# A change to a kernel

A Trainium2 kernel in raw Bass for eight cores. Each change is traced through the code before it is run; then its result is given, and at the end why.

## The inputs

From the reference program:

~~~python
D_MODEL = 1024
BATCH = 16
SEQ = 2048
DEPTH = 2
MEM_LEN = 256
N_MIXERS = 2
N_RET_LAYERS = (DEPTH + 1) // 2
N_CONV_LAYERS = DEPTH // 2
MIX_WIDTH = 2 * D_MODEL
XATTN_HEADS = 4
XATTN_WIDTH = MIX_WIDTH // 4
XATTN_HEAD_DIM = XATTN_WIDTH // XATTN_HEADS
BRANCH_WIDTH = MIX_WIDTH - XATTN_WIDTH
RET_HEADS = 8
RET_QK_DIM = D_MODEL // RET_HEADS
RET_V_DIM = BRANCH_WIDTH // RET_HEADS
CHUNK = 128
CONV_WIDTH = 31
ROPE_BASE = 10000.0
EPS = 1e-6
RET_IN_WIDTH = 2 * D_MODEL + BRANCH_WIDTH + XATTN_WIDTH + MIX_WIDTH
CONV_IN_WIDTH = 2 * BRANCH_WIDTH + XATTN_WIDTH + MIX_WIDTH
def setup_inputs(seed: int = 0) -> dict:
    key = jax.random.key(seed)
    ks = jax.random.split(key, 20)
    f32 = jnp.float32
    nrm = lambda k, shape, scale: jax.random.normal(k, shape, f32) * scale
    x = jax.random.normal(ks[0], (BATCH, SEQ, D_MODEL), f32)
    mem = jax.random.normal(ks[1], (BATCH, MEM_LEN, D_MODEL), f32)
    offset = jax.random.randint(ks[2], (BATCH, 1), 0, 1024, dtype=jnp.int32)
    positions = offset + jnp.arange(SEQ, dtype=jnp.int32)[None, :]
    return {
        "x": x,
        "mem": mem,
        "positions": positions,
        "mem_norm_g": 1.0 + nrm(ks[3], (D_MODEL,), 0.02),
        "w_mem_kv": nrm(ks[4], (D_MODEL, 2 * XATTN_WIDTH), D_MODEL ** -0.5),
        "norm_pre_g": 1.0 + nrm(ks[5], (DEPTH, D_MODEL), 0.02),
        "norm_post_g": 1.0 + nrm(ks[6], (DEPTH, D_MODEL), 0.02),
        "ret_w_in": nrm(ks[7], (N_RET_LAYERS, D_MODEL, RET_IN_WIDTH), D_MODEL ** -0.5),
        "ret_w_out": nrm(ks[8], (N_RET_LAYERS, MIX_WIDTH, D_MODEL), MIX_WIDTH ** -0.5),
        "conv_w_in": nrm(ks[9], (N_CONV_LAYERS, D_MODEL, CONV_IN_WIDTH), D_MODEL ** -0.5),
        "conv_dw_w": nrm(ks[10], (N_CONV_LAYERS, CONV_WIDTH, BRANCH_WIDTH), CONV_WIDTH ** -0.5),
        "conv_dw_b": nrm(ks[11], (N_CONV_LAYERS, BRANCH_WIDTH), 0.02),
        "conv_ln_g": 1.0 + nrm(ks[12], (N_CONV_LAYERS, BRANCH_WIDTH), 0.02),
        "conv_ln_b": nrm(ks[13], (N_CONV_LAYERS, BRANCH_WIDTH), 0.02),
        "conv_w_out": nrm(ks[14], (N_CONV_LAYERS, MIX_WIDTH, D_MODEL), MIX_WIDTH ** -0.5),
    }
~~~

## The kernel

This version passes the check below. Parts that the changes do not touch are left out, as marked.

~~~python
import math
import numpy as np
from contextlib import ExitStack
import concourse.bass as bass
import concourse.mybir as mybir
from concourse.bass_utils import run_bass_kernel_spmd
F32 = mybir.dt.float32
BF16 = mybir.dt.bfloat16
I32 = mybir.dt.int32
AF = mybir.ActivationFunctionType
ALU = mybir.AluOpType
AX = mybir.AxisListType
D = 1024
MEM = 256
EPS = 1e-6
NH = 8
DV = 192
BW = 1536
CW = 31
NCH = 4
T = NCH * 128
RET_IN = 6144
CONV_IN = 5632
KB = 1024
RW = T + 28
MAGIC = 12582912.0
TWO_PI = 2.0 * math.pi
L0_ORDER = list(range(12))
L1_ORDER = [0, 3, 1, 4, 2, 5, 6, 7, 8, 9, 10]
# ... lines 30 to 37 left out
    def up(self, name, key):
        self.total[name] = self.total.get(name, 0) + 1
        self.now[name, key] = self.total[name]
    def at(self, name, key):
        return 1 if self.known is None else self.known[name, key]
    def full(self, key):
        return (0, 1) if self.known is None else self.known_banks[key][:2]
    def empty(self, key):
        return (0, 1) if self.known is None else self.known_banks[key][2:]
# ... lines 47 to 59 left out
    mask = causal[:, None, :] * (g ** -128.0)[None, :, None]
    c["c_mask"] = mask.astype(np.float32)
    xi = g[:, None] ** (idx[None, :] + 1.0)
    c["c_xi"] = np.ascontiguousarray(np.broadcast_to(xi[None], (128, NH, 128))).astype(np.float32)
    zs = (g[None, :] ** (127.0 - idx[:, None])) * (128.0 ** -0.5)
# ... lines 65 to 74 left out
def emit(nc, N, nseq, seqlen):
    ngs = seqlen // T
    ng = nseq * ngs
    ntok = nseq * seqlen
    ncht = ntok // 128
    consts, cdec = make_consts()
    def din(name, shape, dt=F32):
        return nc.dram_tensor(name, list(shape), dt, kind="ExternalInput").ap()
    x_d = din("x", [ntok, D])
    mem_d = din("mem", [nseq * MEM, D])
    pos_d = din("pos", [128, ncht], I32)
    wkv_d = din("w_mem_kv", [D, D])
    w_in_d = [din("ret_w_in", [D, RET_IN]), din("conv_w_in", [D, CONV_IN])]
    w_out_d = [din("ret_w_out", [2048, D]), din("conv_w_out", [2048, D])]
    gmem_d = din("g_mem", [128, 8])
    gpre_d = din("g_pre", [128, 2, 8])
    gpost_d = din("g_post", [128, 2, D])
    dw_d = din("dw_w", [128, 12 * 32])
    dwb_d = din("dw_b", [128, 12])
    lng_d = din("ln_g", [128, 12])
    lnb_d = din("ln_b", [128, 12])
    cd = {k: din(k, v.shape) for k, v in consts.items()}
    out_d = nc.dram_tensor("out", [ntok, D], F32, kind="ExternalOutput").ap()
    wkv_s = nc.dram_tensor("wkv_s", [2, 128, 8, 512], BF16).ap()
    win_s = [nc.dram_tensor("win0_s", [12, 128, 8, 512], BF16).ap(),
# ... lines 100 to 106 stand in the diff
        def sem(name):
            return st.enter_context(nc.semaphore(name))
        X = sb("X", [128, NCH, D], F32)
        hb = [sb(f"hb{i}", [128, D], BF16) for i in range(2)]
        junk = sb("junk", [128, D], BF16)
        hT = sb("hT", [128, 8, T], BF16)
# ... lines 113 to 115 left out
        def a16(off, n):
            return arena[:, off // 2: off // 2 + n]
        def a32(off, n):
            return arena32[:, off // 4: off // 4 + n]
# ... lines 120 to 135 left out
        RSTD = a32(32 * KB, T)
        NMR = a32(34 * KB, T)
        VAR = a32(36 * KB, T)
# ... lines 139 to 151 stand in the diff
        gluT = sb("gluT", [128, 12, T + 32], BF16)
        ident = sb("ident", [128, 128], BF16)
        ones = sb("ones", [128, 128], BF16)
        invf = sb("invf", [128, 64], F32)
        mask = sb("mask", [128, NH, 128], F32)
        xi = sb("xi", [128, NH, 128], F32)
        zs = sb("zs", [128, NH], F32)
        gmem = sb("gmem", [128, 8], F32)
        gpre = sb("gpre", [128, 2, 8], F32)
        gpost = sb("gpost", [128, 2, D], F32)
        WD = sb("WD", [128, 12, 8, 4, 32], BF16)
        dwb = sb("dwb", [128, 12], F32)
        lng = sb("lng", [128, 12], F32)
        lnb = sb("lnb", [128, 12], F32)
        mhalf = sb("mhalf", [128, 4], F32)
# ... lines 167 to 173 stand in the diff
        psum = st.enter_context(nc.psum_tensor("psum", [128, 8, 512], F32))
        psum16 = psum.bitcast(BF16)
        def bank(i):
            return psum[:, i, :]
        def bank16(i):
            return psum16[:, i, :]
        def o_part(ob, n):
            return bank(ob + n // 2)[:, (n % 2) * DV:(n % 2) * DV + DV]
        def cell(i, n):
            return small[:, 4 * i:4 * i + n]
        n_ss = [cell(0 + i, 4) for i in range(2)]
        n_rs = [cell(2 + i, 4) for i in range(2)]
        m_ss = [cell(4 + i, 1) for i in range(2)]
        m_rs = [cell(6 + i, 1) for i in range(2)]
# ... lines 188 to 195 stand in the diff
        s_cast = {}
        for b in range(2):
            s_cast["kv", b] = sem(f"wkv_cast{b}")
        for L, order in ((0, L0_ORDER), (1, L1_ORDER)):
            for b in order:
                s_cast["in", L, b] = sem(f"win{L}_cast{b}")
            for b in range(2):
                s_cast["out", L, b] = sem(f"wout{L}_cast{b}")
        s_ws = [sem(f"ws_in{i}") for i in range(3)]
# ... lines 205 to 212 stand in the diff
        s_sq = sem("square_sum")
        s_ms = sem("mean_square")
        s_rstd = sem("rstd")
        s_hb = sem("normed_row")
        s_qk = sem("rotated_tile")
        s_stbf = sem("state_bf")
# ... lines 219 to 227 stand in the diff
        s_lst = sem("ln_sum")
        s_ln = sem("ln_stat")
        s_std = sem("ln_std")
# ... lines 231 to 256 left out
        def full(key):
            b, n = N.full(key)
            return s_full[b], n
# ... lines 260 to 266 stand in the diff
            def tensor_program(t):
# ... lines 268 to 270 left out
                def fill(key, b, pair=False):
                    banks = (b, b + 1) if pair else (b,)
                    for i in {owed[x] for x in banks if x in owed}:
                        t.wait_ge(s_free[i[0]], i[1])
                    freed[b] += 1
                    for x in banks:
                        owed[x] = (b, freed[b])
                    filled[banks[-1]] += 1
                    N.banks[key] = (banks[-1], filled[banks[-1]], b, freed[b])
                def mm(out, pairs):
                    ins = None
                    for i, (l, r) in enumerate(pairs):
                        ins = t.matmul(out, lhsT=l, rhs=r, start=(i == 0), stop=(i == len(pairs) - 1))
                    return ins
                def transposes(b, src, n):
                    ins = None
                    for k in range(n):
                        ins = t.transpose(out=bank16(b)[:, k * 128:(k + 1) * 128],
                                          in_=src[:, k * 128:(k + 1) * 128], identity=ident[:])
                    return ins
# ... lines 291 to 379 left out
                def tail(g, c):
                    t.wait_ge(*empty(("o", g, c, 0)))
                    t.wait_ge(*empty(("o", g, c, 1)))
                    for p in range(2):
# ... lines 384 to 406 stand in the diff
                        for nb in range(2):
                            ins = mm(bank(b0 + nb), [(yT[:, m, c * 128:(c + 1) * 128], Wo[nb][:, m, :])
# ... lines 409 to 425 left out
                def up_and_gate(g, cb):
                    i, s = cb // 4, cb % 4
                    for kind, wk, b in (("u", ("in1", g, i), 2 * (cb % 2)), ("g", ("in1", g, 3 + i), 2 * (cb % 2) + 1)):
                        if s == 0:
                            t.wait_ge(*w_in(wk))
                        fill((kind, g, cb), b)
                        mm(bank(b), [(WS[w_slot(wk)][:, k, s * 128:(s + 1) * 128], hT[:, k, :]) for k in range(8)]
# ... lines 433 to 439 stand in the diff
                    for q in range(8):
                        for c in range(4):
                            ins = t.matmul(bank(b)[32 * c:32 * c + 32, :], lhsT=WD[:, cb, q, c, :],
                                           rhs=R[cb % 2][:, c, 4 * q:4 * q + T], start=(q == 0), stop=(q == 7))
                    ins.then_inc(s_full[b], 1)
                def ln_sums(g, cb):
                    if cb == 0:
                        fill(("lm", g), 6)
                        fill(("lq", g), 7)
                    t.wait_ge(s_yb, N.at("yb", (g, cb, 0)))
                    t.matmul(bank(6), lhsT=ones[:], rhs=ybb[cb % 2], start=(cb == 0), stop=(cb == 11)
                             ).then_inc(s_full[6] if cb == 11 else s_lst, 1)
                    if cb < 11:
                        N.up("lst", (g, cb, 0))
                    t.wait_ge(s_yb, N.at("yb", (g, cb, 1)))
                    t.matmul(bank(7), lhsT=ones[:], rhs=ysqb[cb % 2], start=(cb == 0), stop=(cb == 11)
                             ).then_inc(s_full[7] if cb == 11 else s_lst, 1)
                    if cb < 11:
                        N.up("lst", (g, cb, 1))
                def layer1(g, gs):
# ... lines 460 to 472 stand in the diff
                t.wait_ge(s_ident, 32)
                for s, gs_ in seqs:
                    mem_kv(s)
                    for g in gs_:
                        layer0(g, g - gs_[0])
# ... lines 478 to 519 stand in the diff
                        v.tensor_scalar(out=m_rs[mc], in0=m_ss[mc], scalar1=1.0 / D, scalar2=EPS,
                                        op0=ALU.mult, op1=ALU.add).then_inc(s_ms, 1)
                        N.up("ms", ("mem", s, mc))
# ... lines 523 to 532 left out
                def norm(L, g):
# ... lines 534 to 538 left out
                    for c in range(NCH):
                        b = N.full(("tr", L, g, c))[0]
                        v.wait_ge(*full(("tr", L, g, c)))
                        v.tensor_tensor(out=hT[:, :, c * 128:(c + 1) * 128],
                                        in0=bank16(b).rearrange("p (k t) -> p k t", k=8),
                                        in1=gpre[:, L, :].unsqueeze(2).broadcast_to([128, 8, 128]), op=ALU.mult
# ... lines 545 to 551 stand in the diff
                        v.wait_ge(*full(("qk", g, blk, c)))
                        if i >= 2:
                            v.wait_ge(s_qk, N.at("qk", (g,) + tiles[i - 2]))
# ... lines 555 to 612 left out
                def tail(g, c):
                    for p in range(2):
                        v.wait_ge(*empty(("ont", g, c, p)))
                        v.wait_ge(*empty(("fm", 0, g, 19)))
                        v.tensor_tensor(out=yT[:, 6 * p:6 * p + 6, c * 128:(c + 1) * 128],
                                        in0=ontT[:, 6 * p:6 * p + 6, :],
                                        in1=yT[:, 6 * p:6 * p + 6, c * 128:(c + 1) * 128], op=ALU.mult
# ... lines 620 to 639 stand in the diff
                        v.wait_ge(s_sq, N.at("sq", ("op", L, g, c, 1)))
                        v.tensor_tensor(out=o_rs[c], in0=o_ss[c][:, 0:1], in1=o_ss[c][:, 1:2], op=ALU.add
                                        ).then_inc(s_stat, 1)
# ... lines 643 to 654 left out
                        v.scalar_tensor_tensor(out=X[:, c, :], in0=otmp, scalar=o_rs[c], in1=X[:, c, :],
                                               op0=ALU.mult, op1=ALU.add).then_inc(s_res, 1)
                        N.up("res", (L, g, c))
# ... lines 658 to 663 stand in the diff
                        N.up("stat", ("zero", g))
                        v.wait_ge(s_stat, N.at("stat", ("zero", g)))
# ... lines 666 to 676 left out
                def layer1(g, gs):
# ... lines 678 to 704 left out
                    for cb in range(12):
# ... lines 706 to 714 left out
                        v.wait_ge(*empty(("fm", 1, g, 4 + cb)))
                        v.tensor_tensor(out=yT[:, cb, :], in0=ab[cb % 2], in1=yT[:, cb, :], op=ALU.mult
                                        ).then_inc(s_yt, 1)
# ... lines 718 to 726 stand in the diff
            @block.scalar
            def scalar_program(a):
                prior = {}
                def square(out, in_, accum, key):
                    if "sq" in prior:
                        a.wait_ge(s_sq, N.at("sq", prior["sq"]))
                    ins = a.activation(out=out, in_=in_, func=AF.Square, accum_out=accum)
# ... lines 734 to 750 stand in the diff
                        square(junk[:], X[:, mc, :], m_ss[mc], ("mem", s, mc))
                        a.wait_ge(s_rstd, N.at("rstd", ("mem", s, mc)))
# ... lines 753 to 820 left out
                def tail(g, c):
                    for p in range(2):
                        b = N.full(("ont", g, c, p))[0]
                        a.wait_ge(*full(("ont", g, c, p)))
                        if c:
                            a.wait_ge(s_yt, N.at("yt", (0, g, c - 1, p)))
                        a.activation(out=ontT[:, 6 * p:6 * p + 6, :],
# ... lines 828 to 841 stand in the diff
                        a.wait_ge(*full(("op", L, g, c)))
                        for nb in range(2):
                            square(junk[:, 0:512], bank(b0 + nb), o_ss[c][:, nb:nb + 1], ("op", L, g, c, nb))
                def layer0(g, gs):
# ... lines 846 to 851 stand in the diff
                    for c in range(1, NCH):
# ... lines 853 to 857 left out
                    mem_attn(0, g)
# ... lines 859 to 865 stand in the diff
                            a.wait_ge(*full(("g", g, cb)))
# ... lines 867 to 874 stand in the diff
                                         ).then_inc(s_free[b], 1)
                            a.wait_ge(*empty(("cv", g, cb)))
# ... lines 877 to 892 left out
                    for j in range(4, 20):
                        feature_major(1, g, j, j + 1)
                        cb = j - 4
                        if cb < 12:
                            a.wait_ge(s_z, N.at("z", (g, cb, 1)))
                            if cb >= 2:
                                a.wait_ge(s_yt, N.at("yt", (1, g, cb - 2)))
                            a.activation(out=ab[cb % 2], in_=zb[cb % 2], func=AF.Silu, scale=lng[:, cb:cb + 1],
                                         bias=lnb[:, cb:cb + 1]).then_inc(s_act, 1)
# ... lines 902 to 912 stand in the diff
            @block.gpsimd
            def pool_program(p):
                p.dma_start(out=ident[:], in_=cd["c_ident"]).then_inc(s_ident, 16)
                p.dma_start(out=ones[:], in_=cd["c_ones"]).then_inc(s_ident, 16)
                p.dma_start(out=eye32, in_=cd["c_eye32"]).then_inc(s_taps, 16)
                p.dma_start(out=dws, in_=dw_d).then_inc(s_taps, 16)
                p.memset(mhalf[:], -0.5).then_inc(s_fill, 1)
# ... lines 920 to 937 stand in the diff
                    N.up("rstd", key)
                def out_proj(L, g):
                    for c in range(NCH):
# ... lines 941 to 946 stand in the diff
                                in1=eye32.unsqueeze(1).broadcast_to([128, 12 * 32, 32]), op=ALU.mult
                                ).then_inc(s_fill, 1)
                N.up("fill", "taps")
                p.wait_ge(s_fill, N.at("fill", "taps"))
# ... lines 951 to 959 stand in the diff
                                p.tensor_tensor(out=dst[:, c, (blk % 2) * 512:(blk % 2) * 512 + 512],
                                                in0=t1b[c % 2], in1=t2b[c % 2], op=ALU.add).then_inc(s_qk, 1)
                                N.up("qk", (g, blk, c))
                        if g == gs_[0]:
                            if g:
                                p.wait_ge(s_stbf, N.at("stbf", (g, 0, 1)))
                            p.memset(state_bf[:], 0.0).then_inc(s_fill, 1)
# ... lines 967 to 972 stand in the diff
                        power(n_rs[1], 4, (1, g))
                        if g == gs_[0]:
                            if g:
                                p.wait_ge(s_hist, N.at("hist", g - 1))
                            p.memset(gluT[:, :, 0:30], 0.0).then_inc(s_fill, 1)
                            N.up("fill", ("glu", g))
# ... lines 979 to 987 stand in the diff
                    i = issued[0]
# ... lines 989 to 1002 left out
                def wo_prefetch(L, g):
                    for nb in range(2):
                        q.wait_ge(s_cast["out", L, nb], 16)
                        if L == 0:
                            q.wait_ge(*full(("d", g, NCH - 1, 1, 1)))
# ... lines 1008 to 1040 stand in the diff
                        tok0 = g * T
                        for c in range(NCH):
                            if g > gs_[0] or (s and c >= 2):
                                q.wait_ge(s_xs[c], 16 * g)
                            elif c < 2:
# ... lines 1046 to 1063 stand in the diff
                            w_issue()
                        wo_prefetch(1, g)
# ... lines 1066 to 1083 left out
    mem = np.ascontiguousarray(inputs["mem"][sl]).reshape(-1, D)
    pos = np.ascontiguousarray(inputs["positions"][sl]).reshape(-1)
    ncht = pos.shape[0] // 128
# ... lines 1087 to 1123 left out
~~~

## The check

Each version is built for the chip and then run in the instruction-level simulator with its race detector on. The run must end, and the outputs must be finite and agree with the reference within bounds. A version can fail by a data race, a semaphore race, a deadlock, NaN or inf, wrong values, a read of memory that it has not written, or a refusal by the build. The simulator fills memory that was never written with NaN and refuses most reads of bytes that still belong to an earlier tile.

## Change 1, to the kernel above

~~~diff
--- before.py
+++ after.py
@@ -100,7 +100,7 @@
              nc.dram_tensor("win1_s", [11, 128, 8, 512], BF16).ap()]
     wout_s = [nc.dram_tensor("wout0_s", [2, 128, 16, 512], BF16).ap(),
               nc.dram_tensor("wout1_s", [2, 128, 16, 512], BF16).ap()]
-    rope_s = nc.dram_tensor("rope_s", [3, 128, ncht, 64], F32).ap()
+    glu_s = nc.dram_tensor("glu_s", [12, 128, T + 32], BF16).ap()
     with ExitStack() as st:
         def sb(name, shape, dtype):
             return st.enter_context(nc.sbuf_tensor(name, list(shape), dtype))
@@ -139,13 +139,11 @@
         zb = [a32((38 + 2 * i) * KB, T) for i in range(2)]
         ab = [a16((42 + i) * KB, T) for i in range(2)]
         R = [a16(38 * KB + 4 * RW * 2 * i, 4 * RW).rearrange("p (c w) -> p c w", c=4) for i in range(2)]
-        xtmp = a32(52 * KB, T)
-        rinv = a32(54 * KB, T)
+        Pb = [a16((52 + 2 * i) * KB, 4 * MEM).rearrange("p (h m) -> p h m", h=4) for i in range(2)]
         dws = a32(54 * KB, 12 * 32)
         eye32 = a32(54 * KB + 1536, 32)
         xqT = sb("xqT", [128, 4, T], BF16)
         yT = sb("yT", [128, 16, T], BF16)
-        pT = [sb(f"pT{i}", [128, T], BF16) for i in range(2)]
         ontT = sb("ontT", [128, 12, 128], BF16)
         state = sb("state", [128, NH, DV], F32)
         state_bf = sb("state_bf", [128, NH, DV], BF16)
@@ -167,7 +165,7 @@
         rope = sb("rope", [128, 3, NCH, 64], F32)
         posi = sb("posi", [128, ncht], I32)
         posf = sb("posf", [128, ncht], F32)
-        ang, red, rt = [a32(i * KB, NCH * 64).rearrange("p (c d) -> p c d", c=NCH) for i in range(3)]
+        ang, rt, red_s, red_c = [a32((47 + i) * KB, NCH * 64).rearrange("p (c d) -> p c d", c=NCH) for i in range(4)]
         memkT = sb("memkT", [128, 4, MEM], BF16)
         memv = sb("memv", [128, 2, 512], BF16)
         small = sb("small", [128, 256], F32)
@@ -188,8 +186,11 @@
         o_ss = [cell(8 + i, 2) for i in range(NCH)]
         o_rs = [cell(12 + i, 1) for i in range(NCH)]
         r_sm, r_sq, r_mu, r_rs, r_nm = [[cell(16 + 8 * j + i, 4) for i in range(8)] for j in range(5)]
+        p_mx, p_nm, p_sm, p_rs = [[cell(56 + 2 * j + i, 4) for i in range(2)] for j in range(4)]
+        PT = hT
         s_full = [sem(f"bank_full{b}") for b in range(8)]
         s_free = [sem(f"bank_free{b}") for b in range(8)]
+        s_early = sem("first_consts_in")
         s_const = sem("consts_in")
         s_ident = sem("ident_ones_in")
         s_taps = sem("taps_in")
@@ -205,8 +206,6 @@
         s_wo = [sem(f"wo_in{i}") for i in range(2)]
         s_x = [sem(f"x_in{i}") for i in range(NCH)]
         s_xs = [sem(f"x_out{i}") for i in range(NCH)]
-        s_ropest = sem("rope_out")
-        s_ropeld = sem("rope_in")
         s_ang = sem("rope_angle")
         s_sin = sem("rope_sin")
         s_fill = sem("constant_fill")
@@ -219,9 +218,12 @@
         s_stat = sem("vector_stat")
         s_nm = sem("minus_mean")
         s_yt = sem("y_block")
+        s_max = sem("softmax_minus_max")
+        s_prob = sem("softmax_prob")
         s_res = sem("residual")
         s_z = sem("z_step")
         s_act = sem("ln_silu")
+        s_glu = [sem(f"glu_out{i}") for i in range(2)]
         s_rep = [sem(f"glu_copies{i}") for i in range(2)]
         s_hist = sem("glu_history")
         s_yb = sem("y_bf")
@@ -260,7 +262,7 @@
         def empty(key):
             b, n = N.empty(key)
             return s_free[b], n
-        n_const = 11 * 16
+        n_const = 7 * 16
         seqs = [(s, list(range(s * ngs, (s + 1) * ngs))) for s in range(nseq)]
         with nc.Block() as block:
             @block.tensor
@@ -384,23 +386,45 @@
                         fill(("ont", g, c, p), 2)
                         transposes(2, ONb[c % 2][:, 768 * p:768 * p + 768], 6).then_inc(s_full[2], 1)
                 def mem_attn(L, g):
+                    def scores(c):
+                        for i in range(2):
+                            b = 2 * (c % 2) + i
+                            fill(("ms", L, g, c, i), b)
+                            for h in (2 * i, 2 * i + 1):
+                                ins = t.matmul(bank(b)[:, (h % 2) * MEM:(h % 2) * MEM + MEM],
+                                               lhsT=xqT[:, h, c * 128:(c + 1) * 128], rhs=memkT[:, h, :],
+                                               start=True, stop=True)
+                            ins.then_inc(s_full[b], 1)
+                    def prob_transposes(c):
+                        b = 4 + c % 2
+                        t.wait_ge(s_prob, N.at("prob", (L, g, c)))
+                        fill(("pt", L, g, c), b)
+                        transposes(b, Pb[c % 2].rearrange("p h m -> p (h m)"), 8).then_inc(s_full[b], 1)
                     t.wait_ge(*empty(("fm", L, g, 3)))
+                    scores(0)
+                    scores(1)
+                    prob_transposes(0)
+                    scores(2)
+                    prob_transposes(1)
+                    scores(3)
+                    prob_transposes(2)
+                    prob_transposes(3)
+                    for c in range(NCH):
+                        t.wait_ge(*empty(("pt", L, g, c)))
                     for hd in range(4):
-                        for mc in range(2):
-                            fill(("ms", L, g, hd, mc), mc)
-                            t.matmul(bank(mc), lhsT=memkT[:, hd, mc * 128:(mc + 1) * 128], rhs=xqT[:, hd, :],
-                                     start=True, stop=True).then_inc(s_full[mc], 1)
-                        for mc in range(2):
-                            t.wait_ge(*empty(("ms", L, g, hd, mc)))
-                        fill(("mo", L, g, hd), 2)
-                        mm(bank(2), [(memv[:, mc, hd * 128:(hd + 1) * 128], pT[mc][:]) for mc in range(2)]
-                           ).then_inc(s_full[2], 1)
-                        fill(("mz", L, g, hd), 3)
-                        mm(bank(3), [(ones[:], pT[mc][:]) for mc in range(2)]).then_inc(s_full[3], 1)
+                        b = 6 + hd % 2
+                        fill(("mo", L, g, hd), b)
+                        mm(bank(b), [(memv[:, mc, hd * 128:(hd + 1) * 128], PT[:, 2 * hd + mc, :]) for mc in range(2)]
+                           ).then_inc(s_full[b], 1)
                 def out_proj(L, g):
                     for nb in range(2):
                         t.wait_ge(s_wo[nb], 16 * (2 * g + L + 1))
-                    t.wait_ge(s_yt, N.at("yt", (L, g, "end")))
+                    if L == 0:
+                        t.wait_ge(s_yt, N.at("yt", (0, g, NCH - 1, 1)))
+                    else:
+                        t.wait_ge(s_yt, N.at("yt", (1, g, 11)))
+                    for hd in range(4):
+                        t.wait_ge(*empty(("mo", L, g, hd)))
                     for c in range(NCH):
                         b0 = 4 + 2 * (c % 2)
                         fill(("op", L, g, c), b0, pair=True)
@@ -433,7 +457,7 @@
                            ).then_inc(s_full[b], 1)
                 def conv(g, cb):
                     b = 4 + cb % 2
-                    t.wait_ge(s_rep[cb % 2], 256 * (6 * g + cb // 2 + 1))
+                    t.wait_ge(s_rep[cb % 2], 64 * (6 * g + cb // 2 + 1))
                     if g == 0 and cb == 0:
                         t.wait_ge(s_fill, N.at("fill", "taps"))
                     fill(("cv", g, cb), b)
@@ -460,13 +484,13 @@
                     norm(1, g)
                     for c in range(NCH):
                         t.wait_ge(*empty(("tr", 1, g, c)))
-                    for step in range(15):
+                    for step in range(16):
                         if step < 12:
                             up_and_gate(g, step)
-                        if 0 <= step - 2 < 12:
-                            conv(g, step - 2)
                         if 0 <= step - 3 < 12:
-                            ln_sums(g, step - 3)
+                            conv(g, step - 3)
+                        if 0 <= step - 4 < 12:
+                            ln_sums(g, step - 4)
                     feature_major(1, g)
                     mem_attn(1, g)
                     out_proj(1, g)
@@ -478,42 +502,37 @@
                         layer1(g, g - gs_[0])
             @block.vector
             def vector_program(v):
-                def rope_tables():
-                    v.wait_ge(s_const, n_const)
-                    v.tensor_copy(out=posf[:], in_=posi[:]).then_inc(s_ang, 1)
-                    N.up("ang", "posf")
-                    v.wait_ge(s_ang, N.at("ang", "posf"))
-                    for g in range(ng):
-                        if g:
-                            v.wait_ge(s_ang, N.at("ang", (g - 1, 0, 4)))
-                        v.tensor_tensor(out=ang[:], in0=posf[:, g * NCH:(g + 1) * NCH].unsqueeze(2).broadcast_to([128, NCH, 64]),
-                                        in1=invf[:].unsqueeze(1).broadcast_to([128, NCH, 64]), op=ALU.mult
+                def rope_angles(g):
+                    if g == 0:
+                        v.tensor_copy(out=posf[:], in_=posi[:]).then_inc(s_ang, 1)
+                        N.up("ang", "posf")
+                        v.wait_ge(s_ang, N.at("ang", "posf"))
+                    v.tensor_tensor(out=ang[:], in0=posf[:, g * NCH:(g + 1) * NCH].unsqueeze(2).broadcast_to([128, NCH, 64]),
+                                    in1=invf[:].unsqueeze(1).broadcast_to([128, NCH, 64]), op=ALU.mult
+                                    ).then_inc(s_ang, 1)
+                    N.up("ang", (g, "ang"))
+                    v.wait_ge(s_ang, N.at("ang", (g, "ang")))
+                    for which, shift, red in ((1, 0.0, red_s), (0, math.pi / 2, red_c)):
+                        v.tensor_scalar(out=red[:], in0=ang[:], scalar1=shift, scalar2=1.0 / TWO_PI,
+                                        op0=ALU.add, op1=ALU.mult).then_inc(s_ang, 1)
+                        N.up("ang", (g, which, 0))
+                        v.wait_ge(s_ang, N.at("ang", (g, which, 0)))
+                        v.tensor_scalar(out=rt[:], in0=red[:], scalar1=MAGIC, scalar2=None, op0=ALU.add
                                         ).then_inc(s_ang, 1)
-                        N.up("ang", (g, "ang"))
-                        v.wait_ge(s_ang, N.at("ang", (g, "ang")))
-                        for which, shift in ((1, 0.0), (0, math.pi / 2)):
-                            before = (g, 1) if which == 0 else (g - 1, 0)
-                            if before[0] >= 0:
-                                v.wait_ge(s_sin, N.at("sin", before))
-                            v.tensor_scalar(out=red[:], in0=ang[:], scalar1=shift, scalar2=1.0 / TWO_PI,
-                                            op0=ALU.add, op1=ALU.mult).then_inc(s_ang, 1)
-                            N.up("ang", (g, which, 0))
-                            v.wait_ge(s_ang, N.at("ang", (g, which, 0)))
-                            v.tensor_scalar(out=rt[:], in0=red[:], scalar1=MAGIC, scalar2=None, op0=ALU.add
-                                            ).then_inc(s_ang, 1)
-                            N.up("ang", (g, which, 1))
-                            v.wait_ge(s_ang, N.at("ang", (g, which, 1)))
-                            v.tensor_scalar(out=red[:], in0=rt[:], scalar1=-MAGIC, scalar2=-TWO_PI,
-                                            op0=ALU.add, op1=ALU.mult).then_inc(s_ang, 1)
-                            N.up("ang", (g, which, 2))
-                            v.wait_ge(s_ang, N.at("ang", (g, which, 2)))
-                            v.scalar_tensor_tensor(out=rt[:], in0=ang[:], scalar=shift, in1=red[:],
-                                                   op0=ALU.add, op1=ALU.add).then_inc(s_ang, 1)
-                            N.up("ang", (g, which, 3))
-                            v.wait_ge(s_ang, N.at("ang", (g, which, 3)))
-                            v.tensor_scalar(out=red[:], in0=rt[:], scalar1=3.14159, scalar2=-3.14159,
-                                            op0=ALU.min, op1=ALU.max).then_inc(s_ang, 1)
-                            N.up("ang", (g, which, 4))
+                        N.up("ang", (g, which, 1))
+                        v.wait_ge(s_ang, N.at("ang", (g, which, 1)))
+                        v.tensor_scalar(out=red[:], in0=rt[:], scalar1=-MAGIC, scalar2=-TWO_PI,
+                                        op0=ALU.add, op1=ALU.mult).then_inc(s_ang, 1)
+                        N.up("ang", (g, which, 2))
+                        v.wait_ge(s_ang, N.at("ang", (g, which, 2)))
+                        v.scalar_tensor_tensor(out=rt[:], in0=ang[:], scalar=shift, in1=red[:],
+                                               op0=ALU.add, op1=ALU.add).then_inc(s_ang, 1)
+                        N.up("ang", (g, which, 3))
+                        v.wait_ge(s_ang, N.at("ang", (g, which, 3)))
+                        v.tensor_scalar(out=red[:], in0=rt[:], scalar1=3.14159, scalar2=-3.14159,
+                                        op0=ALU.min, op1=ALU.max).then_inc(s_ang, 1)
+                        N.up("ang", (g, which, 4))
+                        v.wait_ge(s_ang, N.at("ang", (g, which, 4)))
                 def mem_kv(s):
                     for mc in range(2):
                         v.wait_ge(s_sq, N.at("sq", ("mem", s, mc)))
@@ -545,7 +564,7 @@
                                         ).then_inc(s_free[b], 1)
                 def rotate(g):
                     cosb, sinb, nsinb = rope[:, 0], rope[:, 1], rope[:, 2]
-                    v.wait_ge(s_ropeld, 16 * (g + 1))
+                    v.wait_ge(s_sin, N.at("sin", (g, 2)))
                     tiles = [(blk, c) for blk in range(4) for c in range(NCH)]
                     for i, (blk, c) in enumerate(tiles):
                         b = N.full(("qk", g, blk, c))[0]
@@ -620,20 +639,43 @@
                                         ).then_inc(s_yt, 1)
                         N.up("yt", (0, g, c, p))
                 def mem_attn(L, g):
+                    def maximum(c):
+                        for i in range(2):
+                            b = N.full(("ms", L, g, c, i))[0]
+                            v.wait_ge(*full(("ms", L, g, c, i)))
+                            ins = v.tensor_reduce(out=p_mx[c % 2][:, 2 * i:2 * i + 2],
+                                                  in_=bank(b).rearrange("p (h m) -> p h m", h=2), axis=AX.X, op=ALU.max)
+                        ins.then_inc(s_stat, 1)
+                        N.up("stat", ("mx", L, g, c))
+                        v.wait_ge(s_stat, N.at("stat", ("mx", L, g, c)))
+                        v.tensor_scalar(out=p_nm[c % 2], in0=p_mx[c % 2], scalar1=-(128.0 ** -0.5), scalar2=None,
+                                        op0=ALU.mult).then_inc(s_max, 1)
+                        N.up("max", (L, g, c))
+                    def normalise(c):
+                        v.wait_ge(*empty(("ms", L, g, c, 0)))
+                        v.wait_ge(*empty(("ms", L, g, c, 1)))
+                        v.reciprocal(out=p_rs[c % 2], in_=p_sm[c % 2]).then_inc(s_stat, 1)
+                        N.up("stat", ("rs", L, g, c))
+                        v.wait_ge(s_stat, N.at("stat", ("rs", L, g, c)))
+                        for h in range(4):
+                            ins = v.tensor_scalar(out=Pb[c % 2][:, h, :], in0=Pb[c % 2][:, h, :],
+                                                  scalar1=p_rs[c % 2][:, h:h + 1], scalar2=None, op0=ALU.mult)
+                        ins.then_inc(s_prob, 1)
+                        N.up("prob", (L, g, c))
+                    maximum(0)
+                    maximum(1)
+                    normalise(0)
+                    maximum(2)
+                    normalise(1)
+                    maximum(3)
+                    normalise(2)
+                    normalise(3)
+                    v.wait_ge(*empty(("fm", L, g, 19)))
                     for hd in range(4):
-                        b = N.full(("mz", L, g, hd))[0]
-                        v.wait_ge(*full(("mz", L, g, hd)))
-                        v.reciprocal(out=rinv[:], in_=bank(b)).then_inc(s_free[b], 1)
-                        v.wait_ge(*empty(("mz", L, g, hd)))
                         b = N.full(("mo", L, g, hd))[0]
                         v.wait_ge(*full(("mo", L, g, hd)))
-                        v.tensor_tensor(out=xtmp[:], in0=bank(b), in1=rinv[:], op=ALU.mult).then_inc(s_free[b], 1)
-                        v.wait_ge(*empty(("mo", L, g, hd)))
-                        v.wait_ge(*empty(("fm", L, g, 19)))
-                        v.tensor_tensor(out=yT[:, 12 + hd, :], in0=xtmp[:], in1=yT[:, 12 + hd, :], op=ALU.mult
-                                        ).then_inc(s_yt, 1)
-                        N.up("yt", (L, g, "end" if hd == 3 else ("mem", hd)))
-                        v.wait_ge(s_yt, N.at("yt", (L, g, "end" if hd == 3 else ("mem", hd))))
+                        v.tensor_tensor(out=yT[:, 12 + hd, :], in0=bank(b), in1=yT[:, 12 + hd, :], op=ALU.mult
+                                        ).then_inc(s_free[b], 1)
                 def out_proj(L, g):
                     for c in range(NCH):
                         b0 = 4 + 2 * (c % 2)
@@ -658,6 +700,9 @@
                 def layer0(g, gs):
                     norm(0, g)
                     rotate(g)
+                    if g + 1 < ng:
+                        v.wait_ge(s_qk, N.at("qk", (g, 3, NCH - 1)))
+                        rope_angles(g + 1)
                     if gs == 0:
                         v.wait_ge(s_fill, N.at("fill", ("stbf", g)))
                         v.memset(state[:], 0.0).then_inc(s_stat, 1)
@@ -718,9 +763,12 @@
                         N.up("yt", (1, g, cb))
                     mem_attn(1, g)
                     out_proj(1, g)
-                rope_tables()
+                v.wait_ge(s_early, 64)
+                rope_angles(0)
                 for s, gs_ in seqs:
                     mem_kv(s)
+                    if s == 0:
+                        v.wait_ge(s_const, n_const)
                     for g in gs_:
                         layer0(g, g - gs_[0])
                         layer1(g, g - gs_[0])
@@ -734,17 +782,14 @@
                     ins.then_inc(s_sq, 1)
                     N.up("sq", key)
                     prior["sq"] = key
-                def rope_tables():
-                    for g in range(ng):
-                        if g:
-                            a.wait_ge(s_ropest, 16 * g)
-                        for which in (1, 0):
-                            a.wait_ge(s_ang, N.at("ang", (g, which, 4)))
-                            a.activation(out=rope[:, which], in_=red[:], func=AF.Sin).then_inc(s_sin, 1)
-                            N.up("sin", (g, which))
-                        a.wait_ge(s_sin, N.at("sin", (g, 1)))
-                        a.mul(out=rope[:, 2], in_=rope[:, 1], mul=-1.0).then_inc(s_sin, 1)
-                        N.up("sin", (g, 2))
+                def rope_sines(g):
+                    for which, red in ((1, red_s), (0, red_c)):
+                        a.wait_ge(s_ang, N.at("ang", (g, which, 4)))
+                        a.activation(out=rope[:, which], in_=red[:], func=AF.Sin).then_inc(s_sin, 1)
+                        N.up("sin", (g, which))
+                    a.wait_ge(s_sin, N.at("sin", (g, 1)))
+                    a.mul(out=rope[:, 2], in_=rope[:, 1], mul=-1.0).then_inc(s_sin, 1)
+                    N.up("sin", (g, 2))
                 def mem_kv(s):
                     for mc in range(2):
                         a.wait_ge(s_x[mc], 16 * (1 + s * (1 + ngs)))
@@ -828,14 +873,31 @@
                                      in_=bank16(b)[:, 0:768].rearrange("p (m t) -> p m t", m=6), func=AF.Copy
                                      ).then_inc(s_free[b], 1)
                 def mem_attn(L, g):
-                    for hd in range(4):
-                        for mc in range(2):
-                            b = N.full(("ms", L, g, hd, mc))[0]
-                            a.wait_ge(*full(("ms", L, g, hd, mc)))
-                            if hd:
-                                a.wait_ge(*full(("mz", L, g, hd - 1)))
-                            a.activation(out=pT[mc][:], in_=bank(b), func=AF.Exp, scale=128.0 ** -0.5
-                                         ).then_inc(s_free[b], 1)
+                    def exps(c):
+                        a.wait_ge(s_max, N.at("max", (L, g, c)))
+                        if c >= 2:
+                            a.wait_ge(*full(("pt", L, g, c - 2)))
+                        for h in range(4):
+                            b = N.full(("ms", L, g, c, h // 2))[0]
+                            ins = a.activation(out=Pb[c % 2][:, h, :], in_=bank(b)[:, (h % 2) * MEM:(h % 2) * MEM + MEM],
+                                               func=AF.Exp, scale=128.0 ** -0.5, bias=p_nm[c % 2][:, h:h + 1],
+                                               accum_out=p_sm[c % 2][:, h:h + 1])
+                            if h % 2:
+                                ins.then_inc(s_free[b], 1)
+                    def keep_transposed(c):
+                        b = N.full(("pt", L, g, c))[0]
+                        a.wait_ge(*full(("pt", L, g, c)))
+                        a.activation(out=PT[:, :, c * 128:(c + 1) * 128],
+                                     in_=bank16(b).rearrange("p (x t) -> p x t", x=8), func=AF.Copy
+                                     ).then_inc(s_free[b], 1)
+                    exps(0)
+                    exps(1)
+                    keep_transposed(0)
+                    exps(2)
+                    keep_transposed(1)
+                    exps(3)
+                    keep_transposed(2)
+                    keep_transposed(3)
                 def out_proj(L, g):
                     for c in range(NCH):
                         b0 = 4 + 2 * (c % 2)
@@ -846,6 +908,8 @@
                     norm(0, g)
                     values(g)
                     feature_major(0, g, 0, 20)
+                    if g + 1 < ng:
+                        rope_sines(g + 1)
                     head(g, 0)
                     half(g, 0, 0, gs)
                     half(g, 0, 1, gs)
@@ -859,7 +923,7 @@
                     out_proj(0, g)
                 def layer1(g, gs):
                     norm(1, g)
-                    for step in range(14):
+                    for step in range(15):
                         if step < 12:
                             cb = step
                             b = N.full(("g", g, cb))[0]
@@ -867,8 +931,8 @@
                             if cb >= 2:
                                 a.wait_ge(*empty(("u", g, cb - 2)))
                             a.activation(out=sigb[cb % 2], in_=bank(b), func=AF.Sigmoid).then_inc(s_free[b], 1)
-                        if step >= 2:
-                            cb = step - 2
+                        if step >= 3:
+                            cb = step - 3
                             b = N.full(("cv", g, cb))[0]
                             a.wait_ge(*full(("cv", g, cb)))
                             a.activation(out=convT[:, cb, :], in_=bank(b), func=AF.Identity, bias=dwb[:, cb:cb + 1]
@@ -902,11 +966,12 @@
                             N.up("act", (g, cb))
                     mem_attn(1, g)
                     out_proj(1, g)
-                a.wait_ge(s_const, n_const)
-                a.wait_ge(s_ident, 32)
-                rope_tables()
+                rope_sines(0)
                 for s, gs_ in seqs:
                     mem_kv(s)
+                    if s == 0:
+                        a.wait_ge(s_const, n_const)
+                        a.wait_ge(s_ident, 32)
                     for g in gs_:
                         layer0(g, g - gs_[0])
                         layer1(g, g - gs_[0])
@@ -920,18 +985,17 @@
                 N.up("fill", "mhalf")
                 p.memset(gluT[:, :, T + 30:T + 32], 0.0).then_inc(s_fill, 1)
                 N.up("fill", "last_tap")
-                for b in range(2):
-                    p.dma_start(out=wkv_s[b], in_=wkv_d.rearrange("(k p) n -> p k n", p=128)[:, :, b * 512:b * 512 + 512]
-                                ).then_inc(s_cast["kv", b], 16)
-                for L, order in ((0, L0_ORDER), (1, L1_ORDER)):
-                    for b in order:
-                        p.dma_start(out=win_s[L][b],
-                                    in_=w_in_d[L].rearrange("(k p) n -> p k n", p=128)[:, :, b * 512:b * 512 + 512]
-                                    ).then_inc(s_cast["in", L, b], 16)
-                    for b in range(2):
-                        p.dma_start(out=wout_s[L][b],
-                                    in_=w_out_d[L].rearrange("(k p) n -> p k n", p=128)[:, :, b * 512:b * 512 + 512]
-                                    ).then_inc(s_cast["out", L, b], 16)
+                units = [("kv", 0, b) for b in range(2)] + [("in", 0, b) for b in L0_ORDER] + \
+                        [("out", 0, b) for b in range(2)] + [("in", 1, b) for b in L1_ORDER] + \
+                        [("out", 1, b) for b in range(2)]
+                dst_of = {"kv": [wkv_s], "in": win_s, "out": wout_s}
+                src_of = {"kv": [wkv_d], "in": w_in_d, "out": w_out_d}
+                def casts(i, j):
+                    for kind, L, b in units[i:j]:
+                        done = s_cast["kv", b] if kind == "kv" else s_cast[kind, L, b]
+                        p.dma_start(out=dst_of[kind][L][b],
+                                    in_=src_of[kind][L].rearrange("(k p) n -> p k n", p=128)[:, :, b * 512:b * 512 + 512]
+                                    ).then_inc(done, 16)
                 def power(x, n, key):
                     p.wait_ge(s_ms, N.at("ms", key))
                     p.tensor_tensor(out=x, in0=x, in1=mhalf[:, 0:n], op=ALU.pow).then_inc(s_rstd, 1)
@@ -941,6 +1005,7 @@
                         power(o_rs[c], 1, ("op", L, g, c))
                 def half(g, c, hh):
                     power(r_rs[2 * c + hh], 4, ("o", g, 2 * c + hh))
+                casts(0, 5)
                 p.wait_ge(s_taps, 32)
                 p.tensor_tensor(out=WD[:].rearrange("p b q c i -> p (b q c) i"),
                                 in0=dws.unsqueeze(2).broadcast_to([128, 12 * 32, 32]),
@@ -951,9 +1016,13 @@
                 for s, gs_ in seqs:
                     for mc in range(2):
                         power(m_rs[mc], 1, ("mem", s, mc))
+                    if s == 0:
+                        casts(5, 8)
                     for g in gs_:
                         power(n_rs[0], 4, (0, g))
                         for blk in range(4):
+                            if g == 0:
+                                casts(8 + 3 * blk, 11 + 3 * blk)
                             dst = Qb if blk < 2 else Kb
                             for c in range(NCH):
                                 p.wait_ge(*empty(("qk", g, blk, c)))
@@ -967,6 +1036,8 @@
                             N.up("fill", ("stbf", g))
                             p.wait_ge(s_fill, N.at("fill", ("stbf", g)))
                         for c in range(NCH):
+                            if g == 0:
+                                casts(20 + 3 * c, 23 + 3 * c)
                             half(g, c, 0)
                             half(g, c, 1)
                         out_proj(0, g)
@@ -979,9 +1050,12 @@
                         out_proj(1, g)
             @block.sync
             def sync_program(q):
-                for dst, src in ((invf, cd["c_invf"]), (mask, cd["c_mask"]), (xi, cd["c_xi"]),
-                                 (zs, cd["c_zs"]), (gmem, gmem_d), (gpre, gpre_d), (gpost, gpost_d),
-                                 (dwb, dwb_d), (lng, lng_d), (lnb, lnb_d), (posi, pos_d)):
+                for dst, src in ((posi, pos_d), (invf, cd["c_invf"]), (gmem, gmem_d), (gpre, gpre_d)):
+                    q.dma_start(out=dst[:], in_=src).then_inc(s_early, 16)
+                for mc in range(2):
+                    q.dma_start(out=X[:, mc, :], in_=mem_d[mc * 128:(mc + 1) * 128, :]).then_inc(s_x[mc], 16)
+                for dst, src in ((mask, cd["c_mask"]), (xi, cd["c_xi"]), (zs, cd["c_zs"]), (gpost, gpost_d),
+                                 (dwb, dwb_d), (lng, lng_d), (lnb, lnb_d)):
                     q.dma_start(out=dst[:], in_=src).then_inc(s_const, 16)
                 issued = [0]
                 def w_issue():
@@ -1008,33 +1082,32 @@
                         else:
                             q.wait_ge(s_z, N.at("z", (g, 7 if nb == 0 else 11, 0)))
                         q.dma_start(out=Wo[nb], in_=wout_s[L][nb]).then_inc(s_wo[nb], 16)
-                def copies(g, cb):
+                def glu_out(g, cb):
                     q.wait_ge(*empty(("u", g, cb)))
                     if cb == 0:
                         if g % ngs:
                             q.wait_ge(s_hist, N.at("hist", g - 1))
                         else:
                             q.wait_ge(s_fill, N.at("fill", ("glu", g)))
+                    q.dma_start(out=glu_s[cb], in_=gluT[:, cb, :]).then_inc(s_glu[cb % 2], 16)
+                def copies(g, cb):
+                    q.wait_ge(s_glu[cb % 2], 16 * (6 * g + cb // 2 + 1))
                     if cb >= 2:
                         q.wait_ge(*full(("cv", g, cb - 2)))
                     elif g:
                         q.wait_ge(s_yt, N.at("yt", (1, g - 1, 11)))
-                    for c in range(4):
-                        for r in range(4):
-                            q.dma_start(out=R[cb % 2][32 * r:32 * r + 32, c, :],
-                                        in_=gluT[32 * c:32 * c + 32, cb, r:r + RW]).then_inc(s_rep[cb % 2], 16)
+                    for r in range(4):
+                        q.dma_start(out=R[cb % 2][32 * r:32 * r + 32, :, :],
+                                    in_=glu_s[cb].rearrange("(c i) w -> i c w", c=4)[:, :, r:r + RW]
+                                    ).then_inc(s_rep[cb % 2], 16)
                 for _ in range(3):
                     w_issue()
-                for g in range(ng):
-                    q.wait_ge(s_sin, N.at("sin", (g, 2)))
-                    q.dma_start(out=rope_s[:, :, g * NCH:(g + 1) * NCH, :].rearrange("w p c d -> p w c d"), in_=rope[:]
-                                ).then_inc(s_ropest, 16)
                 for s, gs_ in seqs:
-                    for mc in range(2):
-                        if s:
+                    if s:
+                        for mc in range(2):
                             q.wait_ge(s_xs[mc], 16 * s * ngs)
-                        q.dma_start(out=X[:, mc, :], in_=mem_d[s * MEM + mc * 128:s * MEM + (mc + 1) * 128, :]
-                                    ).then_inc(s_x[mc], 16)
+                            q.dma_start(out=X[:, mc, :], in_=mem_d[s * MEM + mc * 128:s * MEM + (mc + 1) * 128, :]
+                                        ).then_inc(s_x[mc], 16)
                     w_issue()
                     w_issue()
                     for g in gs_:
@@ -1046,18 +1119,15 @@
                                 q.wait_ge(s_hb, N.at("hb", ("mem", s, c)))
                             q.dma_start(out=X[:, c, :], in_=x_d[tok0 + c * 128:tok0 + (c + 1) * 128, :]
                                         ).then_inc(s_x[c], 16)
-                        if g == 0:
-                            q.wait_ge(s_ropest, 16 * ng)
-                        else:
-                            q.wait_ge(*empty(("qk", g - 1, 3, NCH - 1)))
-                        q.dma_start(out=rope[:], in_=rope_s[:, :, g * NCH:(g + 1) * NCH, :].rearrange("w p c d -> p w c d")
-                                    ).then_inc(s_ropeld, 16)
                         for _ in range(12):
                             w_issue()
                         wo_prefetch(0, g)
-                        for cb in range(12):
-                            copies(g, cb)
-                            if cb % 4 == 2:
+                        for step in range(13):
+                            if step < 12:
+                                glu_out(g, step)
+                            if step >= 1:
+                                copies(g, step - 1)
+                            if step in (3, 7, 11):
                                 w_issue()
                                 w_issue()
                         for _ in range(5):
~~~

### Trace

1. The hunks in order, facts only.
   - `rope_s` goes, and DRAM `glu_s` [12,128,544] BF16 arrives.
   - `xtmp`, `rinv` and `pT` go. `Pb` takes two 2 KiB tiles at 52 and 54 KB. `ang, rt, red_s, red_c` move to 47..50 KB.
   - New cells are `p_mx, p_nm, p_sm, p_rs`, with `PT = hT`. New semaphores are `s_early, s_max, s_prob, s_glu`; `s_ropest, s_ropeld` go. `n_const` becomes 112.
   - Tensor: softmax scores are rewritten token-major (banks 0-3, 4-5, 6-7). `out_proj` has new waits, `s_rep` counts 64 per block, and conv and ln lag one step more.
   - Vector and scalar: rope per group, softmax with maximum, `s_const` waits moved.
   - Pool: casts split up. Sync: constants reordered, GLU copies through DRAM.

2. Sizes. `small` has 256 columns. The last new cell is 56+2*3+1 = 63, columns 252..255, which fits. The r cells end at 16+32+7 = 55, so nothing overlaps. `R` is 2*4*540*2 = 8640 bytes from 38 KB and ends below 47 KB. Each angle tile is 256 floats, 1 KiB, so they span 47..51 KB, below `Pb` at 52. SBUF shrinks by `pT`.

3. Constants. `s_early` gets four DMAs and vector waits for 64, the full count. `s_const` gets mask, xi, zs, gpost, dwb, lng, lnb: seven, 112. Does anything in mem_kv read a constant before its wait? gmem and gpre are in the early four. Scalar has no early wait, but its `s_rstd` wait in mem_kv follows Pool's power, which follows vector's `s_ms`, after `s_early`. `rope_sines(0)` follows `s_ang`. This closes on the printed waits.

4. Rope. Vector writes `red_s` and `red_c` for g+1 after rotate(g). Are the sines of g finished with them? rotate(g) starts with `v.wait_ge(s_sin, N.at("sin", (g, 2)))`, count 3(g+1), all three scalar operations. Does scalar overwrite `rope` while rotate(g) reads it? Scalar waits `s_ang` of (g+1, 1, 4), which vector issues after rotate(g) and after `s_qk` of its last tile, itself produced from vector's products. Ordered. For which=0, `rt` is rewritten only after the wait on `(g, 1, 4)`; `red_c` is a separate tile. What else lives at 47..51 KB in layer 0 stands in left-out lines. The added `s_qk` wait covers any rotate temporary there, and `rotate(0)` waits for the sines.

5. Rope progress. Scalar's `rope_sines(g+1)` needs vector's angles, which need Pool's last `s_qk` add. That add needs the qk matmuls and vector's products, none of which depends on scalar's later `head`. No cycle appears.

6. Softmax banks. c=0 uses banks 0 and 1, c=1 banks 2 and 3, c=2 banks 0 and 1 again. Each fill owes one free; `if h % 2: ins.then_inc(s_free[b], 1)` gives one at h=1 and one at h=3. Vector's reduce gives none, but `s_max` puts it before the exponentials. So the next fill follows both readers, and scalar and vector never read one bank together. The two `start=True` matmuls in a bank write disjoint columns and neither accumulates; the Trainium skill's PSUM page says the first flag clears bits and not data.

7. Order in softmax, by engine.
   - Tensor: scores 0, 1, transposes 0 (needs prob 0), scores 2 (needs exps 0), transposes 1, scores 3, transposes 2, 3.
   - Vector: max 0, max 1, norm 0 (exps 0), max 2 (scores 2), norm 1, max 3, norm 2, 3.
   - Scalar: exps 0, 1, keep 0, exps 2, keep 1, exps 3, keep 2, 3.
   
   Each need is earlier in its producer's list, and transposes 2 into bank 4 wait for keep 0. No cycle.

8. Reuse of the small tiles. `p_nm[0]` is rewritten by max 2 after norm 0, which waited for exps 0 through both `empty(("ms",...))`. `p_sm[0]` is rewritten by exps 2 after full pt 0, which follows prob 0, after the reciprocal. `Pb[0]` is rewritten under the same wait, after the transposes read it. `p_rs[0]` is rewritten at norm 2, after exps 2, after prob 0. Ordered. The two reduces share one increment, on the second; vector is strict FIFO by the Trainium skill's TensorE page, and its VectorE page has the next op start only after the pipe empties, so the read of `p_mx` waits behind both.

9. Arithmetic. Scores are tokens by 256 per head. The bias is minus scale times maximum, matching `scale=128.0 ** -0.5`. `accum_out` is the sum per token. Flattened block k = 2h+mc transposes into `PT[:, 2h+mc, c*128:...]`, and the mo matmul reads `PT[:, 2*hd+mc, :]` with `memv[:, mc, hd*128:...]`. Indices agree. Eight 128-wide bf16 blocks are exactly one 2 KiB bank.

10. `PT` is `hT`. Could scalar overwrite `hT` while projections read it? keep 0 waits full pt 0, issued after all feature-major matmuls; the same page has matmuls complete in program order. The mo matmuls read after `empty(("pt",...))` for all c. The next norm's vector write waits a transpose issued after mo. Closed.

11. out_proj. Old "end" is replaced by yt (0,g,3,1) or (1,g,11), plus four `empty(("mo",...))`. Vector frees mo in the instruction that writes `yT[:, 12+hd]`, after fm 19. All 16 rows are covered. Printed lines use no old key.

12. `Pb[1]` overlays dws and eye32. Pool reads those for `WD`, waits its own `s_fill`, then does the mem powers on which everything later depends, so the first exponential is long after.

13. GLU through DRAM. `glu_out` waits empty u, and at cb 0 history or zero fill. It reads all 544 columns: 0..29 filled, 30..541 from the product, 542..543 from the last_tap memset, earlier on the same Pool count. `copies` wait `16 * (6 * g + cb // 2 + 1)`: cb 0 gives 16 and cb 11 gives 96. glu_out(cb+2) is issued after copies(cb) waited, so one DMA per semaphore is in flight. Source `(c i) w -> i c w` sliced r..r+540 (543 at most) lands at partitions 32r+i, as before. `s_rep` gets 4*16 = 64, and copies(cb+2) wait full cv cb. The next group's write to `glu_s[cb]` follows u matmuls after conv(g), which waited for the copies. Closed.

14. Shifted steps. conv runs cb 0..11 at steps 3..14 and ln at 4..15 of `range(16)`. Scalar handles cv at step-3 under `range(15)`. Sync at step s needs u(s) and cv(s-3), and tensor's up(s) precedes conv(s-3) in step s. conv(s-3) needs copies issued at sync step s-2. w_issue at 3, 7, 11 reloads slots whose blocks finish at those cb, and block 4 is issued before up(4). Vector's layer 1 loop is left out; even with a lag of two it could only need conv(s-2), which needs up(s+1) on banks freed by u(s-1).

15. Casts. 2+12+2+11+2 = 29 units; slices 0-5, 5-8, 8-20, 20-29 cover each once. kv and L0 blocks 0..2 are the first five; block 3 (unit 5) is cast before the first norm power. Sync's 12 issues reach L1 units 16..18, cast by blk 3, for which Pool needs only qk blocks already cast. The first sequence's mem loads of X are issued before any w_issue. No cycle.

16. No fault survives. The riskiest new access is `PT` written over `hT`, closed by `a.wait_ge(*full(("pt", L, g, c)))` behind the in-order matmuls. What remains open is the left-out arena use at 47..51 KB between rotate and the sines. The forecast is a pass.

Verdict before the run: it passes the check (chance of passing: 83 in 100).

### Result

The version passed the check. It also gave the right result on a Trainium2 chip.

## Why change 1 passed

A near version deadlocked:

~~~text
DeadlockException: Deadlock detected!
simulate(): machine quiescent with 5 timeline(s) still parked — deadlock:
  Core 0: SP is stuck at I-28488 (EventSemaphore, just before kernel.py:1082): wout1_cast1 (Sem148) is 0 and must be >= 16. Nothing found on this core adds to it.
  Core 0: ACT is stuck at I-23656 (EventSemaphore, just before kernel.py:781): bank_full5 (Sem105) is 25 and must be >= 26. PE I-2204 (Matmult, kernel.py:285) would add 1, but comes 39 instructions after I-2165, where PE is stuck; 184 more instructions would add to it.
[cut]
~~~

From that version to this one:

~~~diff
--- before.py
+++ after.py
@@ -1023,5 +1023,5 @@
                         for blk in range(4):
                             if g == 0:
-                                casts(8 + 5 * blk, 13 + 5 * blk)
+                                casts(8 + 3 * blk, 11 + 3 * blk)
                             dst = Qb if blk < 2 else Kb
                             for c in range(NCH):
@@ -1037,4 +1037,6 @@
                             p.wait_ge(s_fill, N.at("fill", ("stbf", g)))
                         for c in range(NCH):
+                            if g == 0:
+                                casts(20 + 3 * c, 23 + 3 * c)
                             half(g, c, 0)
                             half(g, c, 1)
~~~

The weight casts are where the near version broke. The change replaces one straight run of casts by hand-written slices, and each semaphore in `s_cast` is raised only by its own cast.

`units` holds 2 + 12 + 2 + 11 + 2 = 29 entries, indices 0 to 28, the last being `("out", 1, 1)`. The passing slices are 0 to 5, 5 to 8, then `casts(8 + 3 * blk, 11 + 3 * blk)` up to 20, then `casts(20 + 3 * c, 23 + 3 * c)`: 20 to 23, 23 to 26, 26 to 29, and an empty slice at c = 3. Every unit is issued exactly once.

The near version used `casts(8 + 5 * blk, 13 + 5 * blk)`, which stops at 28, so unit 28 was never issued. The message says that: `wout1_cast1` "is 0 and must be >= 16. Nothing found on this core adds to it". SP is parked at `q.wait_ge(s_cast["out", L, nb], 16)` with L = 1, nb = 1, so `Wo[1]` is never loaded with the layer 1 weights. ACT waiting on `bank_full5` is likely the result: `out_proj` on the tensor queue waits `s_wo[nb]` first, and its c = 0 pair fills banks 4 and 5.

The deciding rule, a wait needs an increment that is issued, comes from the code and the message.

The trace in hindsight. The forecast was right. Step 15 decided it: the slices "cover each once", which recounts to 29 units.

One false step. Step 8 says "the next op start only after the pipe empties"; the VectorE page adds that a next op that is not held starts earlier, and that the drain does not make a same-engine read after a write safe. What holds `p_mx` is the wait on `s_stat`, raised by the second reduce on a FIFO engine.

Step 14's vector loop, step 4's use of 47 to 51 KB and step 5's matmul order rested on left-out lines. The pass settles them for the simulator; the correct chip run shows no harm there.

To carry over. When one loop of semaphore-raising transfers is split into hand-written slices, add up the slice ends over every trip and check that the last reaches the list's length, since one missing unit leaves its waiter parked for ever.
